# A change to a kernel

A Trainium2 kernel in Tile. Each change is traced through the code before it is run; then its result is given, and at the end why.

## The inputs

From the reference program:

~~~python
D_MODEL = 1024
BATCH = 1
SEQ = 256
DEPTH = 2
NORM_EPS = 1e-6
N_MOD = 6
Q_BLOCK = 128
NEG_INF = -1e30
SSD_HEADS = 16
SSD_HEAD_DIM = 64
SSD_INNER = SSD_HEADS * SSD_HEAD_DIM
SSD_STATE = 128
SSD_GROUPS = 2
SSD_CONV = 4
SSD_CONV_CH = SSD_INNER + 2 * SSD_GROUPS * SSD_STATE
SSD_CHUNK = 128
MLA_HEADS = 8
MLA_Q_RANK = 384
MLA_KV_RANK = 256
MLA_NOPE = 64
MLA_ROPE = 32
MLA_V = 64
ROPE_THETA = 10000.0
GLA_HEADS = 4
GLA_DK = 128
GLA_DV = 256
GLA_GATE_RANK = 16
GLA_GATE_NORM = 16.0
GLA_CHUNK = 64
NSA_HEADS = 8
NSA_GROUPS = 2
NSA_HEAD_DIM = 64
NSA_CMP_BLOCK = 32
NSA_CMP_STRIDE = 16
NSA_CMP_HIDDEN = 256
NSA_SEL_BLOCK = 64
NSA_N_SEL = 16
NSA_WINDOW = 512
NSA_FORCE = 1e4
FFN_HIDDEN = -(-8 * D_MODEL // (3 * 256)) * 256
L0_SIZES = (SSD_INNER, SSD_CONV_CH, SSD_HEADS, MLA_Q_RANK, MLA_KV_RANK, MLA_ROPE)
L0_IN = sum(L0_SIZES)
L0_CAT = SSD_INNER + MLA_HEADS * MLA_V
L1_IN = sum(L1_SIZES)
L1_CAT = GLA_HEADS * GLA_DV + NSA_HEADS * NSA_HEAD_DIM
DEPTH_2 = 1
def setup_inputs(seed=0):
    out = dict(first_inputs(seed))
    for name, value in second_inputs(seed + 1).items():
        if name != "x":
            out[name + "_2"] = value
    return out
def setup_inputs(seed=0):
    import zlib
    import numpy as np
    out = dict(_drawn_inputs(seed))
    spreads = {}
    factors = {'l0_conv_b': 5.803,
     'l0_d_skip': 2.888,
     'l0_q_a_norm_g': 8.0,
     'l0_kv_a_norm_g': 3.098,
     'l1_ada_b': 2.788,
     'l1_b_gk': 8.0,
     'l1_cmp_pos': 3.804,
     'norm_mix_g_2': 8.0,
     'gmlp_norm_g_2': 8.0,
     'norm_xa_g_2': 8.0,
     'norm_mem_g_2': 8.0,
     'norm_ffn_g_2': 47.104,
     'final_g_2': 32.277}
    for name, (base, spread) in spreads.items():
        noise = np.random.default_rng([zlib.crc32(name.encode()), seed]).standard_normal(out[name].shape)
        drawn = base * np.exp(spread * noise) if base else spread * noise
        out[name] = jnp.asarray(drawn.astype(out[name].dtype))
    for name, factor in factors.items():
        out[name] = (out[name] * factor).astype(out[name].dtype)
    return out
~~~

## The kernel

This version passes the check below. Parts that the changes do not touch are left out, as marked.

~~~python
import contextlib
import math
import numpy as np
import concourse.bass as bass
import concourse.tile as tile
from concourse import mybir
F32 = mybir.dt.float32
F32R = mybir.dt.float32r
B06 = mybir.dt.bfloat16
F16 = mybir.dt.float16
I32 = mybir.dt.int32
U32 = mybir.dt.uint32
# ... lines 13 to 157 left out
def tile_kernel(tc, A, out, tap=None, stop=None):
    nc = tc.nc
    V, S, G, PE = nc.vector, nc.scalar, nc.gpsimd, nc.tensor
# ... lines 161 to 163 left out
    with contextlib.ExitStack() as ctx:
# ... lines 165 to 264 left out
        def tail(acc, parts, post, between=None):
            turns = []
            for tb in range(2):
# ... lines 268 to 270 left out
                turns.append(post(acc[tb], tb))
# ... lines 272 to 276 left out
        def lin_k(src, pool, chunks, post, turn, pre, keep=3, begun=None):
# ... lines 278 to 280 left out
            for k, get in enumerate(chunks):
# ... lines 282 to 292 left out
                else:
                    parts.append((a, w))
# ... lines 295 to 307 left out
        V.tensor_scalar(ident, it, 0.0, None, op0=ALU.is_equal)
# ... lines 309 to 316 left out
        def rms_steps(groups, n, out, eng=None):
            ng = len(groups)
            ps = ps_at([128, 2, ng], name="ss")
# ... lines 320 to 340 left out
            for g in range(ng):
# ... lines 342 to 346 left out
                out.append(o)
        def rsqrt(r, ss, scale):
            v, y, a = r[:, 0], r[:, 1], r[:, 2]
            V.tensor_scalar(v, ss, scale, EPS, op0=ALU.mult, op1=ALU.add)
# ... lines 351 to 387 left out
        def rows(cols):
            gr = early.tile([128, 2, 512], F32, name="gr", tag="gr", bufs=1)
            for half in range(2):
                p = ps_at([128, 4, 128], name="gr")
                for c in range(4):
                    d = pools.hp.tile([128, 128], F32, name="dg", tag="dg", bufs=3)
                    V.tensor_scalar(d, ident, cols[:, 4 * half + c:4 * half + c + 1], None, op0=ALU.mult)
                    PE.matmul(p[:, c], ones, d, start=True, stop=True)
                S.activation(gr[:, half], p.rearrange("p a b -> p (a b)"), AF.Copy)
            return gr
# ... lines 398 to 474 left out
        der = [cst.tile([128, 32], F32, name=f"der{l}") for l in range(2)]
        def ada(l, parts, js=range(8), wpool=None, bufs=2, raw_=False):
            for part in parts:
# ... lines 478 to 492 left out
                if d:
                    V.scalar_tensor_tensor(der[l][:, 8 * d[0]:8 * d[0] + 8], mod[l][:, s], d[2], vec(d[1]),
                                           op0=ALU.add, op1=ALU.mult)
        def pipe(jobs, lag=1):
            wait = []
            for front, back in jobs:
                r = front()
                wait.append((back, r))
# ... lines 501 to 514 left out
        def attend(ap, heads, full=False, first=True, last=True, gate=None, held=None, wait=False):
            w, m = 512 if full else 384, len(heads)
            rng = [(0, 256), (256, 512)] if full else [(0, 128), (128, 384)]
            def front():
                ss = [ps_at([128, w], name="sc") for _ in heads]
                nm = ap.tile([128, 4, m], F32, name="nm", tag="nm", bufs=4)
                for qb, (a, e) in enumerate(rng):
                    for s, (q, k, _, _, bias) in zip(ss, heads):
                        PE.matmul(s[:, a:e], q[:, qb * 128:qb * 128 + 128], k if full or qb else k[:, :128],
                                  start=qb == 0, stop=full, skip_group_check=True)
                if not full:
                    for s, (_, _, _, _, bias) in zip(ss, heads):
# ... lines 527 to 529 left out
                for i, s in enumerate(ss):
                    for qb, (a, e) in enumerate(rng):
                        V.tensor_reduce(nm[:, qb, i:i + 1], s[:, a:e], AX.X, ALU.max, negate=True)
                for i, s in enumerate(ss):
# ... lines 534 to 537 left out
                if gate is not None:
                    V.tensor_tensor(nm[:, 0:2], nm[:, 0:2], gate, op=ALU.mult)
# ... lines 540 to 543 left out
            def back(Ps):
                mats = []
                for P, (_, _, v, o, _) in zip(Ps, heads):
# ... lines 547 to 557 left out
                    mats.append([one, two])
# ... lines 559 to 575 left out
        def layer0():
            with contextlib.ExitStack() as ctx0:
# ... lines 578 to 615 left out
                def scale(k):
# ... lines 617 to 619 left out
                    V.scalar_tensor_tensor(der[0][:, k:k + 1], mod[0][:, j], 1.0, vec("mix_pre0", k),
# ... lines 621 to 634 left out
                for k in range(8):
                    b = mod[0][:, k:k + 1]
                    S.activation(xn[:, k], xn[:, k], AF.Copy, scale=der[0][:, k:k + 1])
# ... lines 638 to 647 left out
                zs = P0.tile([128, 8, T], F32, name="zs")
# ... lines 649 to 777 left out
                def keys(c):
                    if not wk:
                        wk.append(wload(A["wkvb"][0]))
# ... lines 781 to 786 left out
                def vlin():
                    lin_a(A["wkvb"], 1, kn, 2, 2, 512, lambda tb, ps: S.activation(v[:, tb], ps, AF.Copy))
                qs, ks = (4, 5, 6, 6), (4, 5, 6, 7)
                for c in range(8):
                    lin_b(A["w0"], 5 + c, 1, h, 8, 8, 1, lambda _, ps: conv(c, ps))
                    for j in range(2):
                        if c in ((0, 1, 2), (1, 2, 3))[j]:
                            next(steps[j], None)
                    if c > 0:
                        to_xd(c - 1)
                    for u in [i for i in range(4) if qs[i] == c]:
                        lin_b(A["wqb"], u, 1, qn, 3, 3, 2, lambda e, ps: evq(2 * u + e, ps), bank=ps_lo)
                    for u in [i for i in range(4) if ks[i] == c]:
                        keys(u)
                    if c == 7:
                        vlin()
                    fill(1, Q0)
                to_xd(7)
                for u in [i for i in range(4) if ks[i] == 8]:
                    keys(u)
                Q.close()
                W0 = ctx0.enter_context(tpool(name="l0w", bufs=2))
                y = xbc
                py = {}
                def ssm_norm(g):
                    out = []
                    yield from rms_steps([[y[:, 4 * g + i:4 * g + i + 2] for i in (0, 2)]], 512, out, V if g else None)
                    for k in range(4 * g, 4 * g + 4):
                        V.scalar_tensor_tensor(y[:, k], y[:, k], vec("ssm_g", k), out[0], op0=ALU.mult, op1=ALU.mult)
                ssm = [ssm_norm(g) for g in range(2)]
                hs, hm = [], []
                def silu(g):
                    S.activation(zs[:, 4 * g:4 * g + 4], zs[:, 4 * g:4 * g + 4], AF.Silu)
                def ssd_head(hh):
                    c, e, g = hh // 2, hh % 2, hh // 8
                    if e == 0:
                        py[c] = lazy(lambda: ps_lo([128, T], name="py"))
                    def front():
                        p = ps_at([128, 384], name="seg")
                        L = W0.tile([128, 2, 128], F32, name="Lm", tag="Lm", bufs=4)
                        for tb in range(2):
                            S.activation(L[:, tb], strict, AF.Copy, scale=dtt[:, 1, tb, hh:hh + 1])
                        PE.matmul(p[:, 0:256], L[:, 0], UO, start=True, stop=False)
                        PE.matmul(p[:, 128:256], dtt[:, 1, 1, hh:hh + 1].to_broadcast([128, 128]), UO[:, :128],
                                  start=False, stop=True)
                        PE.matmul(p[:, 256:384], L[:, 1], UO[:, :128], start=True, stop=True)
                        E = W0.tile([128, 384], F32, name="E", tag="E", bufs=5)
                        S.activation(E, p, AF.Exp)
                        mark = V.tensor_tensor(E, E, ST[:, g], op=ALU.mult)
                        with tc.issue_after(mark.ins):
                            fill(2 if hh % 2 else 1, W0)
                            if e == 0:
                                lin_b(A["w0"], 18 + c, 1, h, 8, 8, 1, lambda _, ps: S.activation(zs[:, c], ps, AF.Copy))
                        if hh == 9:
                            silu(0)
                        return E
                    def back(E):
                        o = lambda: py[c]()[e * 64:e * 64 + 64]
                        side_by_side(hs, [
                            lambda: PE.matmul(o(), xd[:, 0, hh * 64:hh * 64 + 64], E[:, :256], start=True, stop=False,
                                              skip_group_check=True),
                            lambda: PE.matmul(o()[:, 128:], xd[:, 1, hh * 64:hh * 64 + 64], E[:, 256:], start=False,
                                              stop=True, skip_group_check=True)], e == 0)
                        if e:
                            V.scalar_tensor_tensor(y[:, c], xbc[:, c], vec("dskip", c), py[c](),
                                                   op0=ALU.mult, op1=ALU.add)
                            if c == 4:
                                V.tensor_tensor(y[:, 0:4], y[:, 0:4], zs[:, 0:4], op=ALU.mult)
                        if hh in (10, 11, 12):
                            next(ssm[0], None)
                    return front, back
                po = {}
                def mla_head(hh):
                    c, e = hh // 2, hh % 2
                    if e == 0:
                        po[c] = lazy(lambda: ps_lo([128, T], name="po"))
                    job = attend(W0, [(q[:, hh], kT[:, hh], [v[:, b, hh * 64:hh * 64 + 64] for b in range(2)],
                                       lambda: po[c]()[e * 64:e * 64 + 64], cb)], held=hm, wait=e == 0)
                    if e:
                        job = after(job, lambda: S.activation(om[:, c], po[c](), AF.Copy))
# ... lines 867 to 882 stand in the diff
                gr = grs[0]
                n = raw(early, der[0][:, 16:24], mod[0][:, 24:32])
                pt = P0.tile([128, 2, 2, 512], F32, name="pt", tag="xd", bufs=1)
                lin_k(lambda k: A["wo0"][ks_[k]], W0, [lambda i=i: part(i) for i in range(12)],
                      lambda y, tb: postnorm(y, gr, tb, n, pt), None,
                      lambda: ahead(A["wf0"][0, 0], A["wf0"][0, 1]))
                n.norms()
            nx_.append(n)
            tap("x1", x)
        mvd = ctx.enter_context(tpool(name="mvd", bufs=1, space=bass.MemoryType.DRAM)).tile(
            [128, 2, 512], F32, name="mvd")
        def ffn(l):
            with tpool(name=f"ffn{l}", bufs=2) as F:
                n = nx_.pop()
                h = n.h
                acc = accs()
                def unit(j):
                    def front():
                        bank = ps_at if j == 1 else ps_mm
                        pg, pu = bank([128, T + 2]), bank([128, T + 2])
                        for u, ps in enumerate((pg, pu)):
                            w = wload(A[f"wf{l}"][j, u])
                            mm3s(ps, [(sl(w, k), sl(h, k)) for k in range(8)], True, True)
                        g = F.tile([128, T], F32, name="g", tag="g", bufs=3)
                        up = F.tile([128, T], F32, name="up", tag="up", bufs=2)
                        bg = F.tile([128, 1], F32, name="bg", tag="bg", bufs=3)
                        V.tensor_tensor(g, pg[:, :T], n.r, op=ALU.mult)
                        V.tensor_copy(bg, pg[:, T:T + 1])
                        S.activation(g, g, AF.Silu, bias=bg)
                        V.tensor_tensor(up, pu[:, :T], n.r, op=ALU.mult)
                        V.scalar_tensor_tensor(g, up, pu[:, T:T + 1], g, op0=ALU.add, op1=ALU.mult)
                        a = pair(F, [128, T], "a", bufs=4)
                        mark = split(a, g)
                        with tc.issue_after(mark):
                            if l == 1 and j < 8:
                                ada(1, (5,), (j,), F)
                            if l == 0:
                                for i in range(min(36, 36 * j // 21), min(36, 36 * (j + 1) // 21)):
                                    ada(*((0, (5,)) if i < 8 else (1, (i // 8 - 1,))), (i % 8,), F)
                        return a
                    return front
                keep = 3
                parts = []
                m = raw(F, vec("norm_mem"), ps=lambda tb: ps_at)
                for j in range(22):
                    a = unit(j)()
                    if j in (7, 9):
                        tb = (7, 9).index(j)
                        mt = F.tile([128, 1, 1024], F32, name="mt", tag="mt", bufs=2)
                        nc.sync.dma_start(mt, A["mem"][:, tb:tb + 1])
                        m.turn(tb, halves(mt, 0))
                        norm(halves(mt, 0), m.tok[:, tb:tb + 1])
                    if j == 12:
                        m.spread()
                    if j == 14:
                        gr = rows(der[l][:, 24:32])
                    if j > 0:
                        parts[-1] += (wload(A[f"wd{l}"][j - 1]),)
                        if j <= 22 - keep:
                            both(acc, *parts.pop(), j == 1, False)
                    parts.append((a,))
                parts[-1] += (wload(A[f"wd{l}"][21]),)
                ahead(*[A["xv"][i] if l == 0 else A["xk"][i] for i in range(2)])
                pt = F.tile([128, 2, 2, 512], F32, name="pt", tag="pt", bufs=1)
                n = raw(early, *((der[1][:, 0:8], mod[1][:, 0:8]) if l == 0 else (vec("norm_mix"),)))
                if l == 1:
                    kv_["pool"] = opened("kvm", side="right")
                if l == 0:
                    mt = F.tile([128, 2, 512], F32, name="mvt", tag="mvt", bufs=1)
                    pss = lazy(lambda: [ps_mm([128, 512]) for _ in range(2)])
                else:
                    mt = kv_["k"] = kv_["pool"].pool.tile([128, 4, T], F32, name="mk_")
                def memory(i):
                    if l == 1:
                        return lin_b(A["xk"], i, 1, m.h, 8, 8, 1,
                                     lambda _, ps: V.tensor_tensor(mt[:, i], ps, m.r, op=ALU.mult))
                    w = wload(A["xv"][i])
                    for tb in range(2):
                        for k in range(2):
                            mm3(pss()[tb], sl(m.h, 2 * i + k, slice(tb * 128, tb * 128 + 128)), sl(w, k),
# ... lines 963 to 967 left out
                units = iter(range(4))
# ... lines 969 to 977 left out
            nx_.append(n)
            tap(f"x{2 + 2 * l}", x)
        def layer1():
            with contextlib.ExitStack() as ctx1:
# ... lines 982 to 1196 left out
                def heads(i, br, po):
                    R = [slice(64 * g, 64 * g + 64) for g in range(2)]
                    job = attend(W1, [(nq[R[g], i], ks[R[g], br],
                                       [vsw[:, b, 128 * br + 64 * g:128 * br + 64 * g + 64] for b in range(2)],
                                       lambda g=g: po()[R[g]], ab[:, 4 * g + i]) for g in range(2)],
                                 gate=gb[:, 1 + br, i::4].rearrange("p g q -> p q g"), first=br == 0, last=False)
# ... lines 1203 to 1210 left out
                def gla(hh):
                    if hh % 2 == 0:
                        yg["ss"] = W1.tile([128, 4, 4], F32, name="gss", tag="gss", bufs=2)
# ... lines 1214 to 1220 left out
                    for tb in range(2):
                        sq = pools.hp.tile([128, 512], F32, name="sq", tag="sq", bufs=pools.nq[0])
                        e = 2 * (hh % 2) + tb
                        S.activation(sq[:, :256], p[:, tb], AF.Square, accum_out=yg["ss"][:, 3, e:e + 1])
                def gla_norm(hh):
                    ss = yg["ss"]
                    rsqrt(ss, ss[:, 3], 1.0 / 256)
                    for i in range(2):
                        p = yg[hh + i]
                        t = yg[hh + i] = W1.tile([128, 2, 256], F32, name="yg", tag="yg", bufs=2)
                        for tb in range(2):
                            S.activation(t[:, tb], p[:, tb], AF.Copy, scale=ss[:, 1, 2 * i + tb:2 * i + tb + 1])
# ... lines 1233 to 1239 left out
                moves = iter(range(36, 48))
                def unit(c):
                    if c >= 4:
                        i = next(moves, None)
# ... lines 1244 to 1249 left out
                units = iter(range(16))
                merge(0, gq, gk)
                jobs = []
                for i in range(8):
                    jobs.append(level(i))
                    if i % 2 == 0:
                        po = lazy(lambda: ps_lo([128, T], name="pno"))
                    jobs.append(heads(i // 2, i % 2, po))
                    for _ in range((0, 1, 1, 1, 1, 1, 1, 1)[i]):
                        jobs.append((lambda: unit(next(units)), lambda _: None))
                pipe(jobs, 2)
                tap("AT", AT)
                for f in '01a.w.x.23.c.y.z...':
                    if f == ".":
                        unit(next(units))
# ... lines 1265 to 1275 left out
                gr = rows(der[1][:, 8:16])
                n = raw(early, der[1][:, 16:24], mod[1][:, 24:32])
# ... lines 1278 to 1283 left out
            nx_.append(n)
            tap("x3", x)
        def mix2():
            with contextlib.ExitStack() as ctx2:
# ... lines 1288 to 1328 left out
                rest = iter(range(12, 16))
# ... lines 1330 to 1333 left out
                jobs = []
                for c in range(4):
# ... lines 1336 to 1339 left out
                    jobs.append(after(job, lambda po=po, c=c: split(sl(oa, c), po())))
                    jobs.append((lambda: extra(1), lambda _: None))
                pipe(jobs, 1)
# ... lines 1343 to 1393 left out
            nx_.append(n)
# ... lines 1395 to 1425 left out
        def cross():
            with tpool(name="xa", bufs=1) as P3, tpool(name="xaw", bufs=2) as W3:
# ... lines 1428 to 1444 left out
                jobs = []
                for f in '0a1b2c3dwx':
                    jobs.append(query(int(f)) if f in "0123" else head("abcd".index(f)) if f in "abcd" else
                                (lambda i="wxyz".index(f): xo.go(*((0, 0), (0, 2))[i]), lambda _: None))
                pipe(jobs, 2)
# ... lines 1450 to 1454 left out
        def peer():
            with contextlib.ExitStack() as ctx4:
# ... lines 1457 to 1469 left out
                for tb in range(2):
                    ds.append(N4.pool.tile([128, 128], F32, name="dg", tag="dg", bufs=2))
# ... lines 1472 to 1505 left out
                def route(hh):
# ... lines 1507 to 1522 left out
                    for tb in range(2):
# ... lines 1524 to 1530 left out
                        picks.append((cand, tv, tp))
# ... lines 1532 to 1560 left out
                for hh in range(8):
                    now = route(hh)
                    for i in range(8):
                        next(now)
                        if late and i in (0, 1, 3, 4):
                            next(late, None)
# ... lines 1567 to 1624 left out
                def begin(j):
# ... lines 1626 to 1631 left out
                    parts.append((a, wload(A["pu"][j])))
                    for half in range(2):
                        mm_t(acc, *parts[j], 0, half, j == 0, False)
                jobs = [group(t0) for t0 in range(0, T, 4)]
                for j, at in reversed(list(enumerate((64, 64, 64)))):
                    jobs.insert(at, (lambda j=j: begin(j), lambda _: None))
                pipe(jobs)
# ... lines 1639 to 1700 left out
~~~

## The check

Each version is built for the chip and then run in the instruction-level simulator with its race detector on. The run must end, and the outputs must be finite and agree with the reference within bounds. A version can fail by a data race, a semaphore race, a deadlock, NaN or inf, wrong values, a read of memory that it has not written, or a refusal by the build. The simulator fills memory that was never written with NaN and refuses most reads of bytes that still belong to an earlier tile. Tile gives a tile its slot at its first write; tiles of one tag take their slots in the order in which the code first writes them, while other ready work may be reordered; a deadlock over slots is found when the kernel is built.

## Change 1, to the kernel above

~~~diff
--- before.py
+++ after.py
@@ -867,16 +867,19 @@
                     return job
                 grs = []
                 jobs = []
-                for hh in range(8):
-                    if hh == 3:
-                        jobs.append((lambda: grs.append(rows(der[0][:, 8:16])), lambda _: None))
-                    jobs += [ssd_head(2 * hh), mla_head(hh), ssd_head(2 * hh + 1)]
+                ss, ms = iter(range(16)), iter(range(8))
+                def gate():
+                    silu(1)
+                    V.tensor_tensor(y[:, 4:8], y[:, 4:8], zs[:, 4:8], op=ALU.mult)
+                for f in "smsrsmssmssmsssmssssgmmnnm":
+                    jobs.append({"s": lambda: ssd_head(next(ss)), "m": lambda: mla_head(next(ms)),
+                                 "r": lambda: (lambda: grs.append(rows(der[0][:, 8:16])), lambda _: None),
+                                 "g": lambda: (lambda: None, lambda _: gate()),
+                                 "n": lambda: (lambda: None, lambda _: next(ssm[1], None))}[f]())
                 pipe(jobs, 4)
-                silu(1)
-                V.tensor_tensor(y[:, 4:8], y[:, 4:8], zs[:, 4:8], op=ALU.mult)
                 ks_ = [0, 1, 2, 3, 8, 9, 10, 11, 4, 5, 6, 7]
                 def part(i):
-                    if i in (1, 4, 7):
+                    if i == 1:
                         next(ssm[1], None)
                     k = ks_[i]
                     return om[:, k - 8] if k >= 8 else y[:, k]
~~~

### Trace

1. The diff, in order.
 - The `for hh in range(8)` job list becomes a loop over a 26-character string. Two iterators feed it: `ss` for `ssd_head`, `ms` for `mla_head`. Touched: `W0` tags `Lm`, `E` and `nm`, the `ps_at`/`ps_lo` banks, `zs`, `y`, `om`.
 - `silu(1)` and the multiply `y[:, 4:8] * zs[:, 4:8]` move from after `pipe` into `gate`, run as the back of job `g`.
 - Two `n` jobs advance `ssm[1]` inside the pipe.
 - `part` advances `ssm[1]` only at `i == 1`, no longer at 4 and 7.

2. Are the closures and job shapes right? Each dict value is called at once by `[f]()`, so `next(ss)` and `next(ms)` are evaluated in string order. `ssd_head` returns `front, back`, and `mla_head` returns `job`. `r`, `g` and `n` each return a pair of lambdas. `gate` ignores the front's result through `lambda _`. No late binding on `f` exists, because no inner lambda reads `f`. The shapes fit `for front, back in jobs`.

3. Does the string hold the same heads as before? It splits as `smsr` `sm` `ssm` `ssm` `sssm` `ssss` `g` `mm` `nn` `m`.
 - `s`: 2 + 1 + 2 + 2 + 3 + 4 = 14.
 - `m`: 1 + 1 + 1 + 1 + 1 + 2 + 1 = 8.
 - `r`: 1; `g`: 1; `n`: 2.
 - Total: 14 + 8 + 1 + 1 + 2 = 26, which agrees with the group lengths 4+2+3+3+4+4+1+2+2+1 = 26.
 The old loop made `ssd_head(2 * hh)` and `ssd_head(2 * hh + 1)` for hh 0 to 7, that is 16 heads. `iter(range(16))` offers 16, and only 0 to 13 are drawn. A half-used iterator raises nothing. Heads 14 and 15 never become jobs.

4. Indices, to see where each head stands: head 0 at 0, 1 at 2, 2 at 4, 3 at 6, 4 at 7, 5 at 9, 6 at 10, 7 at 12, 8 at 13, 9 at 14, 10 at 16, 11 at 17, 12 at 18, 13 at 19. `g` stands at 20. The MLA heads stand at 1, 5, 8, 11, 15, 21, 22, 25, so all eight exist and `om[:, 0..3]` are produced for odd heads.

5. What do heads 14 and 15 write that is later read? In `ssd_head`, c = hh // 2, and for e == 0 the front issues `lin_b(A["w0"], 18 + c, ... S.activation(zs[:, c], ps, AF.Copy))`.
 - First trip, hh = 0: c = 0, writes `zs[:, 0]`.
 - Middle, hh = 8: c = 4, writes `zs[:, 4]`.
 - Last, hh = 12: c = 6, writes `zs[:, 6]`; hh = 13 is odd and writes none.
 `zs[:, 7]` has its printed writer only at hh = 14. The tile is created as `zs = P0.tile([128, 8, T], ...)`, and the only other printed writers are `silu`, which operates in place and reads what it writes. Some lines (649 to 777) are left out. They stand before the heads, whose own front produces this projection chunk by chunk, so nothing printed gives a second source.

6. Who reads `zs[:, 7]`? `gate` calls `silu(1)`, which is `S.activation(zs[:, 4:8], zs[:, 4:8], AF.Silu)`. The slice covers chunks 4, 5, 6 and 7. Chunks 4 to 6 were written by heads 8, 10 and 12. Chunk 7 is T fp32 values per partition that no printed instruction wrote. The slot belongs to `zs` from its first write at head 0, so this region is either untouched memory or bytes left from an earlier tile. The read is unconditional and no schedule avoids it.

7. Consequences after the read: the multiply `V.tensor_tensor(y[:, 4:8], y[:, 4:8], zs[:, 4:8], ...)` puts it into `y[:, 7]`. `y = xbc`, so `y[:, 7]` holds the convolution output instead of the scan output plus the `dskip` term, which is wrong even if `zs` were good. The group-1 norm sums chunks 4 to 7 through `y[:, 4 * g + i:4 * g + i + 2]` for i in (0, 2), so all four chunks of the group would be spoiled, and `part` hands them to `lin_k`. Bad values therefore come after the bad read.

8. Is the gate early for the heads that do exist? With lag 4 the backs run in job order, as far as `wait.append((back, r))` shows; lines 501 to 514 are left out. The back of index 20 then follows the back of index 19, which is head 13 and writes `y[:, 6]`. For chunks 4 to 6 the gate comes after the scan result, and Tile tracks the dependencies on `y` and `zs`.

9. Rotation of `E` (`bufs=5`) and `nm` (`bufs=4`): a window of five jobs holds at most four `s`, for example 16 to 19 with 15 or 20, so at most four `E` are held. The window 21 to 25 holds three `m`, so at most three `nm`. Neither tag is exhausted by the new order.

10. Could `po` be held across other `ps_lo` tiles and block? MLA head 4 at 15 only makes the lazy `po[2]`, which head 5 at 21 finishes, and `py[5]` and `py[6]` pass between. The definition of `ps_lo` and its buffer count are left out, as is `side_by_side`, so this stays open and carries little weight. The ssd pairs (12, 13) and earlier are complete, so no held even head is left in `hs`.

11. Count of `ssm[1]` steps: old, 1, 4, 7 gives three `next`. New, two `n` plus `i == 1` gives three. The first comes after `gate`, since 23 is after 20, and the last before `part(8)` reads k = 4. The count closes, given the same generator.

12. `fill(2 if hh % 2 else 1, W0)` is asked for three units fewer (1 for head 14, 2 for head 15). Whether any are left over is in unseen lines. That could only add a later fault.

13. Are the moved operands legal? `silu(1)` is a ScalarE SBUF activation and the multiply a VectorE SBUF operation, both unchanged in form. Nothing here calls for a refusal.

14. Weighing: the certain fault is the string's shortage of two `s`. Its first effect in execution is the `silu(1)` read of `zs[:, 7]`, never written. NaN or wrong numbers would come only after that read. The possible bank-slot question of step 10 is less certain. The forecast is a failure by a read of unwritten memory.

Verdict before the run: it reads memory that it has not written, or goes out of bounds (chance of passing: 6 in 100).

### Result

The version read memory that it had not written, or went out of bounds.

~~~text
RuntimeError: Attempt to read data for sbuf tensor zs_304 (id: 55) accessed memory that's potentially conflicting with
  - wn_233 (line 603, 
~~~

## Trying a fix

Steps 3, 5 and 6 found it. The message's read tensor zs_304 matches the zs that silu(1) reads; its other name, wn_233 (line 603), is likely the earlier tile there, but the list is cut. The repair must supply heads 14 and 15 before g.

~~~diff
--- before.py
+++ after.py
@@ -872,5 +872,5 @@
                     silu(1)
                     V.tensor_tensor(y[:, 4:8], y[:, 4:8], zs[:, 4:8], op=ALU.mult)
-                for f in "smsrsmssmssmsssmssssgmmnnm":
+                for f in "smsrsmssmssmsssmssssmssgmnnm":
                     jobs.append({"s": lambda: ssd_head(next(ss)), "m": lambda: mla_head(next(ms)),
                                  "r": lambda: (lambda: grs.append(rows(der[0][:, 8:16])), lambda _: None),
~~~

The string now holds 16 s, 8 m, one r, one g and two n. Head 14 writes zs[:, 7] and head 15 finishes y[:, 7] before the gate. One m now stands between heads 13 and 14, so, with head 10 likely held for its pair, five E are live, exactly its bufs; six consecutive s would make six. The remaining risk is the left-out bank and pool code, and the restored `fill` calls. A pass is likely. Chance of passing: 86 in 100.

The patched version passed the check.

The run confirms that 16 heads remove the bad read; the patched version was not run on a chip. It cures the fault but moves one `m` earlier, on a guess at left-out lines. The string ends `gmnnm`, so the two `n` and the `i == 1` step of `part` stay as the change had them.

## Why change 1 failed

The deciding rule is the stated check, that bytes of an earlier tile may not be read, together with the code's count of heads. In the passing kernel, `range(8)` with `2 * hh` and `2 * hh + 1` made all 16 heads, and `silu(1)` came after `pipe`.

A chip would be harmed too: by the code, `zs[:, 7]` is stale, and `y[:, 7]` becomes the `xbc` value, without its scan term and `dskip` factor, times that stale gate (not run).

The trace in hindsight. Steps 3, 5 and 6 decided it, and their recount holds. The message settles that `zs` held another tile's bytes, the second of step 6's two possibilities.

Step 12's "could only add a later fault" is a guess, since `fill` is left out. Step 8 leans on the left-out body of `pipe`, and step 10 leaves `ps_lo` and `side_by_side` open. In the patched version the gate still follows the heads, and it passed, so in the simulator that order built and ran. All 16 heads exist there, so the three units of step 12 are asked for again.

Step 11's count of three `next` holds in the patched version too, which also has two `n`. Step 9 counts `E` by the window alone, and the patch also counts a held head.

To carry over. When a regular loop of jobs becomes a hand-written string drawing from iterators, count each letter against its iterator's length, since a half-used iterator raises nothing. Then check that each slice a later whole-range operation reads still has its producing job before it. Recount the whole string after a repair as well: here it has 28 letters, 16 `s`, 8 `m`, one `r`, one `g` and two `n`.
